# Placement of the first attention operand loads within the SP stream of the GLA phase

A Trainium2 kernel in raw Bass, reviewed for correctness before it was run.

## The reference

~~~python
import jax, jax.numpy as jnp
from jax import lax
import numpy as np
D_MODEL = 1024
BATCH = 1
SEQ = 2048
DEPTH = 1
DEC_BATCH = 1
DEC_SEQ = 64
PAST_LEN = 512
CHUNK = 64
Q_BLOCK = 128
MIX_WIDTH = D_MODEL
GLA_WIDTH = MIX_WIDTH // 2
GLA_HEADS = 4
GLA_DV = GLA_WIDTH // GLA_HEADS
GLA_DK = GLA_DV // 2
GLA_KEY = GLA_HEADS * GLA_DK
GATE_RANK = 16
GATE_NORM = 16.0
SB_WIDTH = MIX_WIDTH - GLA_WIDTH
SB_HEADS = 8
SB_HD = SB_WIDTH // SB_HEADS
D_FF = 4 * D_MODEL
EPS = 1e-6
SPLITS = (GLA_KEY, GLA_KEY, GLA_WIDTH, GLA_WIDTH, GATE_RANK, SB_WIDTH, SB_WIDTH, SB_WIDTH)
IN_COLS = sum(SPLITS)
SPLIT_IDX = [int(i) for i in np.cumsum(SPLITS)[:-1]]
kernel_name = 'gla_stickbreaking_hybrid_stream_step'
def rmsnorm(x, g):
    xf = x.astype(jnp.float32)
    return xf * lax.rsqrt(jnp.mean(xf * xf, axis=-1, keepdims=True) + EPS) * g.astype(jnp.float32)
def project(x, norm_g, w_in, w_a2, b_a2, q_g, k_g):
    B, T = x.shape[0], x.shape[1]
    xn = rmsnorm(x, norm_g).astype(x.dtype)
    proj = (xn @ w_in).astype(jnp.float32)
    gq, gk, gv, gate, alr, sq, sk, sv = jnp.split(proj, SPLIT_IDX, axis=-1)
    log_a = jax.nn.log_sigmoid(alr @ w_a2.astype(jnp.float32) + b_a2.astype(jnp.float32)) / GATE_NORM
    def heads(t, h):
        return t.reshape(B, T, h, -1).transpose(0, 2, 1, 3)
    gla = (heads(gq, GLA_HEADS) * GLA_DK ** -0.5, heads(gk, GLA_HEADS), heads(gv, GLA_HEADS), heads(log_a, GLA_HEADS))
    sb = (rmsnorm(sq.reshape(B, T, SB_HEADS, SB_HD), q_g),
          rmsnorm(sk.reshape(B, T, SB_HEADS, SB_HD), k_g),
          sv.reshape(B, T, SB_HEADS, SB_HD))
    return gla, sb, gate
def gla_chunk(S, inp):
    q, k, v, la = inp
    L = q.shape[2]
    b = jnp.cumsum(la, axis=2)
    causal = jnp.tril(jnp.ones((L, L), dtype=bool))
    diff = b[:, :, :, None, :] - b[:, :, None, :, :]
    decay = jnp.exp(jnp.where(causal[None, None, :, :, None], diff, -jnp.inf))
    scores = jnp.einsum('bhtd,bhsd,bhtsd->bhts', q, k, decay)
    o = jnp.einsum('bhts,bhsv->bhtv', scores, v) + jnp.einsum('bhtd,bhdv->bhtv', q * jnp.exp(b), S)
    b_end = b[:, :, -1:, :]
    S_new = jnp.exp(b_end[:, :, 0, :])[..., None] * S + jnp.einsum('bhsd,bhsv->bhdv', k * jnp.exp(b_end - b), v)
    return S_new, o
def gla_prompt(q, k, v, la):
    B, H, T, _ = q.shape
    n = T // CHUNK
    def chunks(t):
        return jnp.moveaxis(t.reshape(B, H, n, CHUNK, t.shape[-1]), 2, 0)
    S0 = jnp.zeros((B, H, GLA_DK, GLA_DV), jnp.float32)
    S, o = lax.scan(gla_chunk, S0, (chunks(q), chunks(k), chunks(v), chunks(la)))
    o = jnp.moveaxis(o, 0, 2).reshape(B, H, T, GLA_DV)
    return S, o
def sb_block(q, q_pos, k, v, k_pos):
    z = jnp.einsum('bqhd,bkhd->bhqk', q, k) * SB_HD ** -0.5
    mask = (k_pos[None, :] < q_pos[:, None])[None, None]
    log_beta = jax.nn.log_sigmoid(z)
    l = jnp.where(mask, jax.nn.log_sigmoid(-z), 0.0)
    c = lax.cumsum(l, axis=3, reverse=True) - l
    w = jnp.where(mask, jnp.exp(log_beta + c), 0.0)
    return jnp.einsum('bhqk,bkhd->bqhd', w, v)
def sb_prompt(q, k, v):
    B, T, H, d = q.shape
    nb = T // Q_BLOCK
    pos = jnp.arange(T)
    qb = jnp.moveaxis(q.reshape(B, nb, Q_BLOCK, H, d), 1, 0)
    starts = jnp.arange(nb) * Q_BLOCK
    out = lax.map(lambda a: sb_block(a[0], a[1] + jnp.arange(Q_BLOCK), k, v, pos), (qb, starts))
    return jnp.moveaxis(out, 0, 1).reshape(B, T, H, d)
def finish(x, o_gla, gate, o_sb, gla_norm_g, w_out, norm2_g, w_up, w_down):
    B, T = x.shape[0], x.shape[1]
    og = rmsnorm(o_gla, gla_norm_g).transpose(0, 2, 1, 3).reshape(B, T, GLA_WIDTH) * jax.nn.silu(gate)
    mix = jnp.concatenate([og, o_sb.reshape(B, T, SB_WIDTH)], axis=-1).astype(x.dtype)
    h = x + mix @ w_out
    u = rmsnorm(h, norm2_g).astype(x.dtype) @ w_up
    return h + jnp.square(jax.nn.relu(u)) @ w_down
def setup_inputs(seed: int = 0) -> dict:
    key = jax.random.key(seed)
    ks = jax.random.split(key, 20)
    f32 = jnp.float32
    nrm = lambda k, s, sc: jax.random.normal(k, s, f32) * sc
    return {
        'x_prompt': nrm(ks[0], (BATCH, SEQ, D_MODEL), 1.0),
        'x_sample': nrm(ks[1], (DEC_BATCH, DEC_SEQ, D_MODEL), 1.0),
        'cache_sb_k': nrm(ks[2], (DEPTH, DEC_BATCH, PAST_LEN, SB_HEADS, SB_HD), 1.0),
        'cache_sb_v': nrm(ks[3], (DEPTH, DEC_BATCH, PAST_LEN, SB_HEADS, SB_HD), 1.0),
        'state_gla': nrm(ks[4], (DEPTH, DEC_BATCH, GLA_HEADS, GLA_DK, GLA_DV), 0.5),
        'norm1_g': 1.0 + nrm(ks[5], (DEPTH, D_MODEL), 0.02),
        'w_in': nrm(ks[6], (DEPTH, D_MODEL, IN_COLS), D_MODEL ** -0.5),
        'w_a2': nrm(ks[7], (DEPTH, GATE_RANK, GLA_KEY), GATE_RANK ** -0.5),
        'b_a2': nrm(ks[8], (DEPTH, GLA_KEY), 0.1),
        'q_norm_g': 1.0 + nrm(ks[9], (DEPTH, SB_HD), 0.02),
        'k_norm_g': 1.0 + nrm(ks[10], (DEPTH, SB_HD), 0.02),
        'gla_norm_g': 1.0 + nrm(ks[11], (DEPTH, GLA_DV), 0.02),
        'w_out': nrm(ks[12], (DEPTH, MIX_WIDTH, D_MODEL), MIX_WIDTH ** -0.5),
        'norm2_g': 1.0 + nrm(ks[13], (DEPTH, D_MODEL), 0.02),
        'w_up': nrm(ks[14], (DEPTH, D_MODEL, D_FF), D_MODEL ** -0.5),
        'w_down': nrm(ks[15], (DEPTH, D_FF, D_MODEL), D_FF ** -0.5),
    }
def reference(x_prompt, x_sample, cache_sb_k, cache_sb_v, state_gla, norm1_g, w_in, w_a2, b_a2,
              q_norm_g, k_norm_g, gla_norm_g, w_out, norm2_g, w_up, w_down):
    dt = x_prompt.dtype
    xp, xs = x_prompt, x_sample
    kp_l, vp_l, sp_l, ks_l, vs_l, ss_l = [], [], [], [], [], []
    P = cache_sb_k.shape[2]
    for l in range(DEPTH):
        lw = (norm1_g[l], w_in[l], w_a2[l], b_a2[l], q_norm_g[l], k_norm_g[l])
        tail = (gla_norm_g[l], w_out[l], norm2_g[l], w_up[l], w_down[l])
        gla_in, (sq, sk, sv), gate = project(xp, *lw)
        S_p, o_g = gla_prompt(*gla_in)
        o_s = sb_prompt(sq, sk, sv)
        xp = finish(xp, o_g, gate, o_s, *tail)
        kp_l.append(sk.astype(dt))
        vp_l.append(sv.astype(dt))
        sp_l.append(S_p.astype(dt))
        T = xs.shape[1]
        gla_in, (sq, sk, sv), gate = project(xs, *lw)
        S_s, o_g = gla_chunk(state_gla[l].astype(jnp.float32), gla_in)
        k_all = jnp.concatenate([cache_sb_k[l].astype(jnp.float32), sk], axis=1)
        v_all = jnp.concatenate([cache_sb_v[l].astype(jnp.float32), sv], axis=1)
        o_s = sb_block(sq, P + jnp.arange(T), k_all, v_all, jnp.arange(P + T))
        xs = finish(xs, o_g, gate, o_s, *tail)
        ks_l.append(sk.astype(dt))
        vs_l.append(sv.astype(dt))
        ss_l.append(S_s.astype(dt))
    return (xp, xs, jnp.stack(kp_l), jnp.stack(vp_l), jnp.stack(sp_l), jnp.stack(ks_l), jnp.stack(vs_l), jnp.stack(ss_l))
_drawn_inputs = setup_inputs
def setup_inputs(seed=0):
    import zlib
    import numpy as np
    out = dict(_drawn_inputs(seed))
    spreads = {}
    factors = {'q_norm_g': 52.858, 'gla_norm_g': 6.638, 'norm2_g': 3.265}
    for name, (base, spread) in spreads.items():
        noise = np.random.default_rng([zlib.crc32(name.encode()), seed]).standard_normal(out[name].shape)
        drawn = base * np.exp(spread * noise) if base else spread * noise
        out[name] = __import__('jax').numpy.asarray(drawn.astype(out[name].dtype))
    for name, factor in factors.items():
        out[name] = (out[name] * factor).astype(out[name].dtype)
    return out
~~~

## The kernel before

This version passed the check below.

Parts that the change does not touch are left out, as marked.

~~~python
from contextlib import ExitStack
import concourse.bass as bass
from concourse import mybir
F32 = mybir.dt.float32
F32R = mybir.dt.float32r
ALU = mybir.AluOpType
ACT = mybir.ActivationFunctionType
AX = mybir.AxisListType
P = 128
D = 1024
KC = D // P
SEQ, DEC, PAST = 2048, 64, 512
TILES = SEQ // P + 1
ROWS = TILES * P
KEYS = SEQ + PAST + P
NEW_KEY_COL = SEQ + PAST
GLA_HEADS, DK, DV = 4, 64, 128
SB_HEADS, HD = 8, 64
RANK = 16
GATE_NORM = 16.0
D_FF = 4 * D
EPS = 1e-6
NEG = -(2.0 ** 100)
CHUNK = 64
LEVELS = (32, 16, 8, 4, 2, 1)
C_GQK, C_GV, C_GATE, C_ALR, C_SQ, C_SK, C_SV = 0, 512, 1024, 1536, 1552, 2064, 2576
GROUP_COLS = (C_SQ, C_SK, C_SV, C_GATE, C_GQK, C_GV)
NG = len(GROUP_COLS)
FULL_BLOCKS = 3
BT = 4
LAST_BT = TILES - FULL_BLOCKS * BT
class Pool:
# ... lines 33 to 42 left out
    def sb(self, name, shape, dt=F32):
        return self.ctx.enter_context(self.nc.sbuf_tensor(f"{self.tag}_{name}", shape, dt))
    def ps(self, name, shape, dt=F32):
        return self.ctx.enter_context(self.nc.psum_tensor(f"{self.tag}_{name}", shape, dt))
    def sem(self, name):
        self.semaphores.append(self.nc.alloc_semaphore(f"{self.tag}_{name}"))
# ... lines 49 to 66 left out
def phase_project(nc, x, cache_k, norm_g, w_in, w_a2, b_a2, qg, kg, ident, qT, kT, new_k, new_v, gqk, gv, sgate, la):
    with Pool(nc, "pj") as m:
# ... lines 69 to 98 left out
        NC = PAST // P
# ... lines 100 to 121 left out
        Q_, K_, V_, GATE_, LAST_ = 0, 1, 2, 3, 5
        TX_USES = 3 * BT + 2
        BANKS, RING = 4, 2
# ... lines 125 to 127 left out
        def _(sp):
# ... lines 129 to 157 left out
            def body(b, nt, last):
# ... lines 159 to 164 left out
                for n in range(len(items) + 2):
                    if n < len(items) and items[n][1] == 1:
                        g = items[n][0]
                        if g + 2 < NG:
                            load_w(b, g + 2)
                        elif not last:
                            load_w(b + 1, g + 2 - NG)
                    if n < len(items) and not last:
                        g, j = items[n]
                        if g == LAST_ - 1 and j >= BT - 2:
                            load_x(b + 1, j - (BT - 2))
                        if g == LAST_ and 1 <= j < 3:
                            load_x(b + 1, j + 1)
                    if 1 <= n <= len(items):
                        g, j = items[n - 1]
                        sample = last and j == nt - 1
                        row = b * BT + j
                        drained = b * NG * BT + n + BANKS
# ... lines 183 to 194 left out
                    if n >= 2:
                        g, j = items[n - 2]
                        if g <= K_:
                            q = g * nt + j
                            stop_at(sp, s_ev, (b * 2 * BT + q + 1) * 2 + RING, s_passed)
                            col = NEW_KEY_COL if g == K_ and last and j == nt - 1 else (b * BT + j) * P
                            sp.dma_start((qT, kT)[g][:, :, bass.ds(col, P)].rearrange("h p k -> p h k"),
                                         raw(stT[:, q % 2])).then_inc(s_sd[q % 2], 16)
# ... lines 203 to 207 left out
        def _(pool):
# ... lines 209 to 225 left out
            def body(b, nt, last):
# ... lines 227 to 229 left out
                for n in range(len(items) + 1):
# ... lines 231 to 242 left out
                    if n >= 1:
                        g, j = items[n - 1]
                        if g <= K_:
# ... lines 246 to 255 left out
                            pool.tensor_tensor(oo, nq[:, q % 2].rearrange("p (h d) -> p h d", d=HD),
                                               g64[:, g:g + 1].to_broadcast([P, SB_HEADS, HD]), ALU.mult).then_inc(s_qg, 1)
                    if n < len(items) and items[n][0] == LAST_ and not last:
                        inverse_rms(b + 1, items[n][1])
            blocks_loop(pool, body)
        @block.scalar
        def _(act):
# ... lines 263 to 304 left out
            def body(b, nt, last):
# ... lines 306 to 320 left out
                for n in range(len(items) + 2):
# ... lines 322 to 343 left out
                    if n >= 2:
                        g, j = items[n - 2]
                        if g <= K_:
# ... lines 347 to 349 left out
                            for a in range(2):
                                act.wait_ge(s_tT, 2 * c + a + 1 + RING)
                                act.activation(stT[:, q % 2, 4 * a:4 * a + 4, :],
                                               tT[:, a].rearrange("p (h k) -> p h k", k=P), ACT.Copy).then_inc(s_ev, 1)
                    if n < len(items) and items[n][1] == 0:
                        g = items[n][0]
                        if g + 1 < NG:
                            split_w(b, g + 1, nt)
                        elif not last:
                            split_w(b + 1, 0, BT)
                    if n < len(items) and not last:
                        g, j = items[n]
                        if (g, j) == (LAST_ - 1, BT - 1):
# ... lines 363 to 371 left out
        def _(dve):
# ... lines 373 to 402 left out
            def body(b, nt, last):
# ... lines 404 to 418 left out
                for n in range(len(items) + 1):
# ... lines 420 to 451 left out
                    if n >= 1:
                        g, j = items[n - 1]
                        if g <= K_:
# ... lines 455 to 457 left out
                            dve.tensor_tensor(stk[:, q % 2, :, 1, :], src.rearrange("p (h d) -> p h d", d=HD),
                                              raw(stk[:, q % 2, :, 0, :]), ALU.subtract).then_inc(s_ql, 1)
                    if n < len(items) and items[n][1] == 0:
                        g = items[n][0]
                        if g + 1 < NG:
                            split_w(b, g + 1)
                        elif not last:
                            split_w(b + 1, 0)
                    if n < len(items) and items[n][0] == LAST_ and not last:
                        j = items[n][1]
                        norm(b + 1, j)
# ... lines 469 to 472 left out
        def _(pe):
            pe.sem_inc(s_pj, BT)
            pe.sem_inc(s_tT, RING)
            pe.wait_ge(s_c, 96)
            pe.wait_ge(s_cs, 3)
            def transposes(b, j):
                pe.wait_ge(s_xn, b * BT + j + 1 + RING)
                for a in range(2):
                    pe.wait_ge(s_txf, b * TX_USES + 2 * j + a + 1)
                    for c in range(4):
                        k = 4 * a + c
                        mm = pe.transpose(tx[:, a, c * P:(c + 1) * P], xn[:, j % 2, k * P:(k + 1) * P], idt[:])
                    mm.then_inc(s_tx, 1)
            for j in range(BT - 1):
                transposes(0, j)
            pe.wait_ge(s_ckl, NC // 2)
            for n in range(2 * NC):
                t, a = n // 2, n % 2
                if t >= 1:
                    pe.wait_ge(s_cke, n - 1)
                for h in range(4):
                    mm = pe.transpose(tT[:, a, h * P:(h + 1) * P],
                                      raw(cks[:, t, 4 * a + h]).rearrange("p a d -> p (a d)"), idt[:])
                mm.then_inc(s_ckt, 1)
            pe.wait_ge(s_cke, 2 * NC)
            pe.wait_ge(s_wal, 1)
            def body(b, nt, last):
                for j in range(BT - 1, nt):
                    transposes(b, j)
                half = nt * P // 2
                for a in range(2):
                    if a == 0:
                        pe.wait_ge(s_txf, b * TX_USES + 2 * nt + RING)
                    for i, (w, xx) in enumerate(((wah, xh), (wah, xl), (wal, xh))):
                        for k in range(KC):
                            mm = pe.matmul(tx[:, a, 0:half], w[:, k, :], xx[:, k, a * half:(a + 1) * half],
                                           start=(i == 0 and k == 0), stop=(i == 2 and k == KC - 1))
                    mm.then_inc(s_tx, 1)
                for j in range(nt):
                    pe.wait_ge(s_txf, b * TX_USES + 2 * nt + RING + max(2, 1 + j))
                    pe.matmul(tx[:, j % 2, 0:256], alrT[0:RANK + 1, j * P:(j + 1) * P], wa2[0:RANK + 1, :],
                              start=True, stop=True).then_inc(s_tx, 1)
                items = slots(nt)
                for n in range(len(items) + 2):
                    if n < len(items):
                        g, j = items[n]
                        if j == 0:
                            pe.wait_ge(s_wl, b * 2 * NG + 2 * g + 2)
                        pe.wait_ge(s_bank, b * NG * BT + n + 1)
                        ts = slice(j * P, (j + 1) * P)
                        for i, (xx, w) in enumerate(((xh, wh), (xh, wl), (xl, wh))):
                            for k in range(KC):
                                mm = pe.matmul(pj[:, n % 4], xx[:, k, ts], w[:, g % 2, k, :],
                                               start=(i == 0 and k == 0), stop=(i == 2 and k == KC - 1))
                        mm.then_inc(s_pj, 1)
                        if g == LAST_ and j >= 1 and not last:
                            transposes(b + 1, j - 1)
                    if n >= 2:
                        g, j = items[n - 2]
                        if g <= K_:
                            q = g * nt + j
                            c = b * 2 * BT + q
                            pe.wait_ge(s_ql, c + 1)
                            for a in range(2):
                                pe.wait_ge(s_ev, 2 * c + a + 1)
                                for h in range(4):
                                    mm = pe.transpose(tT[:, a, h * P:(h + 1) * P],
                                                      raw(stk[:, q % 2, 4 * a + h]).rearrange("p a d -> p (a d)"), idt[:])
                                mm.then_inc(s_tT, 1)
            blocks_loop(pe, body)
NL = len(LEVELS)
DCOLS = (NL + 1) * P
SCOLS = NL * CHUNK + P
def right(ap, level):
    return ap.rearrange("p (n a l) -> p n a l", a=2, l=LEVELS[level])[:, :, 1, :]
def phase_gla(nc, gqk, gv, sgate, la, gla_g, state_in, ident, sum_mats, end_mat, score_mask, mix, new_state, pad_values, load_first):
    with Pool(nc, "gl") as m:
        idt = m.sb("idt", [P, P])
        ones = m.sb("ones", [P, DCOLS + P])
        am = m.sb("am", [P, DCOLS], F32R)
        ae = m.sb("ae", [P, P], F32R)
        mask = m.sb("mask", [P, SCOLS])
        gb = m.sb("gb", [P, GLA_HEADS, DV])
        half_pow = m.sb("half_pow", [P, GLA_HEADS])
        qk = m.sb("qk", [P, 2, 512])
        lat = m.sb("lat", [P, 2, 256])
        lah = m.sb("lah", [P, 2, 256], F32R)
        lal = m.sb("lal", [P, 2, 256], F32R)
        sg = m.sb("sg", [P, 2, 512])
        v = m.sb("v", [P, 2, 512])
        qkT = m.sb("qkT", [P, 2, 4, P])
        ex = m.sb("ex", [P, 2, 2, DCOLS])
        kx = m.sb("kx", [P, 2, 2, NL, P])
        qx = m.sb("qx", [P, 2, 2, NL, P])
        qb = m.sb("qb", [P, 2, 2, 3 * P])
        ken = m.sb("ken", [P, 2, 256])
        ke = m.sb("ke", [P, 2, 256])
        sm = m.sb("sm", [P, GLA_HEADS, SCOLS])
        st = m.sb("st", [P, 2, 2, 2, DV])
        o2 = m.sb("o2", [P, 512])
        ss4 = m.sb("ss4", [P, GLA_HEADS])
        ms4 = m.sb("ms4", [P, GLA_HEADS])
        r4 = m.sb("r4", [P, GLA_HEADS])
        on = m.sb("on", [P, 512])
        sgg = m.sb("sgg", [P, 3, 512])
        mo = m.sb("mo", [P, 2, 512])
        pt = m.ps("pt", [P, 512])
        pd = m.ps("pd", [P, 2, 512])
        pn = m.ps("pn", [P, 512])
        psc = m.ps("psc", [P, 2, 512])
        po = m.ps("po", [P, 512])
        pu = m.ps("pu", [P, 512])
        names = ("c", "cs", "tr", "trq", "trk", "d", "dx", "kx", "qx", "qb", "n", "nx", "ke", "sgg",
                 "ua", "st", "sc", "sm", "lv", "as", "lh", "ll", "o", "sq", "ss", "ms", "r", "on", "mo")
        (s_c, s_cs, s_tr, s_trq, s_trk, s_d, s_dx, s_kx, s_qx, s_qb, s_n, s_nx, s_ke, s_sgg,
         s_ua, s_st, s_sc, s_sm, s_lv, s_as, s_lh, s_ll, s_o, s_sq, s_ss, s_ms, s_r, s_on, s_mo) = [m.sem(n) for n in names]
        s_in, s_v, s_md = m.sems("in", 2), m.sems("v", 2), m.sems("md", 2)
        s_pass_sp, s_pass_pe, s_pass_pool = m.sem("pass_sp"), m.sem("pass_pe"), m.sem("pass_pool")
        s_am, s_vz, s_hin, s_hv = m.sem("am"), m.sem("vz"), m.sem("hin"), m.sem("hv")
        s_si, s_so, s_sp = m.sem("si"), m.sem("so"), m.sem("sp")
        block = m.block()
        LAST = TILES - 1
        def pipeline(eng, slot):
            slot(0, 0, (1,), False)
            slot(0, 1, (1, 2), False)
            with eng.Fori(0, (LAST - 2) // 2) as i:
                slot(i + 1, 0, (3, 1, 2), False)
                slot(i + 1, 1, (3, 1, 2), False)
            slot(LAST // 2, 0, (3, 1, 2), False)
            slot(LAST // 2, 1, (3, 2), True)
            slot(LAST // 2 + 1, 0, (3,), False)
        def before(h, p, n):
            q = p - n
            h = h + q // 2
            return h, q % 2, h * 2 + q % 2
        @block.sync
        def _(sp):
            sp.dma_start(idt[:], ident).then_inc(s_c, 16)
            sp.dma_start(ones[:, 0:DCOLS], sum_mats).then_inc(s_c, 16)
            sp.dma_start(ones[:, DCOLS:DCOLS + P], end_mat).then_inc(s_c, 16)
            sp.dma_start(mask[:], score_mask).then_inc(s_c, 16)
            for h in range(GLA_HEADS):
                sp.dma_start(gb[:, h], bcast_rows(gla_g, DV)).then_inc(s_c, 16)
            def load(h, p):
                t = h * 2 + p
                for dst, src in ((qk, gqk), (lat, la), (sg, sgate)):
                    sp.dma_start(dst[:, p], rows(src, t)).then_inc(s_in[p], 16)
            load(0, 0)
            load(0, 1)
            def slot(h, p, stages, sample):
                t = h * 2 + p
                if 1 in stages:
                    if 3 in stages:
                        sp.wait_ge(s_o, 4 * (t - 1))
                    sp.dma_start(v[:, p], rows(gv, t)).then_inc(s_v[p], 16)
                if sample:
                    sp.wait_ge(s_st, 4 * LAST)
                    ns = st[:, LAST % 2, 0]
                    sp.dma_start(new_state[0].rearrange("(a b) k v -> (b k) a v", b=2), ns).then_inc(s_so, 16)
                    sp.wait_ge(s_so, 16)
                    sp.dma_start(ns, state_in.rearrange("(a b) k v -> (b k) a v", b=2)).then_inc(s_si, 16)
                if 3 in stages:
                    h2, p2, t2 = before(h, p, 2)
                    sp.wait_ge(s_mo, t2 + 1)
                    sp.dma_start(mix[bass.ds(t2 * P, P), 0:512], mo[:, p2]).then_inc(s_md[p2], 16)
                if 1 in stages and 2 in stages and not (isinstance(h, int) and h * 2 + p >= LAST):
                    sp.wait_ge(s_qb, 2 * t)
                    sp.wait_ge(s_ke, t)
                    stop_at(sp, s_sgg, t, s_pass_sp)
                    h1, p1, t1 = before(h, p, -1)
                    load(h1, p1)
            sp.wait_ge(s_vz, 1)
            load_first(sp, s_hin, s_hv)
            pipeline(sp, slot)
            sp.wait_ge(s_hin, 80)
            sp.wait_ge(s_hv, 48)
            sp.wait_ge(s_st, 4 * LAST + 2)
            sp.dma_start(new_state[1].rearrange("(a b) k v -> (b k) a v", b=2), st[:, LAST % 2, 1]).then_inc(s_so, 16)
            sp.wait_ge(s_so, 32)
            sp.wait_ge(s_md[0], 16 * (TILES // 2 + 1))
            sp.wait_ge(s_md[1], 16 * (TILES // 2))
        @block.tensor
        def _(pe):
            pe.wait_ge(s_c, 128)
            pe.wait_ge(s_am, 2)
            def stage1(h, p):
                t = h * 2 + p
                pe.wait_ge(s_in[p], 48 * (h + 1))
                pe.wait_ge(s_trq, t)
                pe.wait_ge(s_trk, t)
                for c in range(4):
                    mm = pe.transpose(pt[:, c * P:(c + 1) * P], qk[:, p, c * P:(c + 1) * P], idt[:])
                mm.then_inc(s_tr, 1)
                pe.wait_ge(s_ll, t + 1)
                for a in range(2):
                    for i, (lo, hi) in enumerate(((0, 512), (512, DCOLS))):
                        pe.wait_ge(s_dx, 4 * t + 2 * a + i - 1 if a or i else 4 * t)
                        pe.matmul(pd[:, i, 0:hi - lo], lah[:, p, a * P:(a + 1) * P], am[:, lo:hi], start=True, stop=False)
                        pe.matmul(pd[:, i, 0:hi - lo], lal[:, p, a * P:(a + 1) * P], am[:, lo:hi],
                                  start=False, stop=True).then_inc(s_d, 1)
                pe.wait_ge(s_nx, t)
                pe.matmul(pn[:, 0:256], ae[:], lah[:, p, :], start=True, stop=False)
                pe.matmul(pn[:, 0:256], ae[:], lal[:, p, :], start=False, stop=True).then_inc(s_n, 1)
            def chunk_update(p, c):
                for hd in range(GLA_HEADS):
                    a, half = hd // 2, slice(64 * (hd % 2), 64 * (hd % 2) + 64)
                    tok = slice(CHUNK * c, CHUNK * c + CHUNK)
                    mm = pe.matmul(pu[half, a * DV:(a + 1) * DV], ke[tok, p, hd * DK:(hd + 1) * DK],
                                   v[tok, p, hd * DV:(hd + 1) * DV], start=True, stop=True)
                mm.then_inc(s_ua, 1)
            def scores(h, p, t, a):
                halves = (slice(0, 64), slice(64, 128))
                pe.wait_ge(s_sm, 4 * t + 2 * a)
                for i in range(NL):
                    for e, half in enumerate(halves):
                        pe.matmul(psc[:, e, i * CHUNK:(i + 1) * CHUNK], kx[half, p, a, i, :], right(qx[half, p, a, i, :], i),
                                  start=True, stop=True)
                for e, half in enumerate(halves):
                    pe.matmul(psc[:, e, NL * CHUNK:SCOLS], qkT[half, p, 2 + a, :], qkT[half, p, a, :],
                              start=True, stop=True).then_inc(s_sc, 1)
            def outputs(h, p, t, hd):
                a, half = hd // 2, slice(64 * (hd % 2), 64 * (hd % 2) + 64)
                dst = po[:, hd * DV:(hd + 1) * DV]
                pe.wait_ge(s_as, 4 * t + hd + 1)
                pe.wait_ge(s_o, 4 * t + hd)
                pe.matmul(dst, sm[:, hd, NL * CHUNK:SCOLS], v[:, p, hd * DV:(hd + 1) * DV], start=True, stop=False)
                pe.matmul(dst, qb[half, p, a, 0:P], st[half, p, 0, a], start=False, stop=False)
                pe.matmul(dst, qb[half, p, a, P:2 * P], st[half, p, 1, a], start=False, stop=True).then_inc(s_o, 1)
            def slot(h, p, stages, sample):
                if 2 in stages:
                    h1, p1, t = before(h, p, 1)
                    pe.wait_ge(s_kx, 2 * t + 1)
                    pe.wait_ge(s_qx, 2 * t + 1)
                    scores(h1, p1, t, 0)
                    pe.wait_ge(s_v[p1], 16 * (h1 + 1))
                    pe.wait_ge(s_ke, t + 1)
                    stop_at(pe, s_st, 4 * t, s_pass_pe)
                    chunk_update(p1, 0)
                    pe.wait_ge(s_kx, 2 * t + 2)
                    pe.wait_ge(s_qx, 2 * t + 2)
                    scores(h1, p1, t, 1)
                    stop_at(pe, s_st, 4 * t + 2, s_pass_pe)
                    chunk_update(p1, 1)
                if 1 in stages:
                    stage1(h, p)
                if 2 in stages:
                    pe.wait_ge(s_on, t)
                    pe.wait_ge(s_qb, 2 * t + 2)
                    if sample:
                        pe.wait_ge(s_si, 16)
                    for hd in range(GLA_HEADS):
                        outputs(h1, p1, t, hd)
            pipeline(pe, slot)
        @block.scalar
        def _(act):
            act.preload_act_table_set("natural_log_exp_and_others")
            act.wait_ge(s_c, 128)
            act.activation(am[:], ones[:, 0:DCOLS], ACT.Copy).then_inc(s_am, 1)
            act.activation(ae[:], ones[:, DCOLS:DCOLS + P], ACT.Copy).then_inc(s_am, 1)
            def slot(h, p, stages, sample):
                if 3 in stages:
                    h2, p2, t2 = before(h, p, 2)
                    act.wait_ge(s_o, 4 * (t2 + 1))
                    act.wait_ge(s_ss, t2)
                    act.activation(o2[:], po[:], ACT.Square).then_inc(s_sq, 1)
                if 1 in stages:
                    t = h * 2 + p
                    act.wait_ge(s_tr, t + 1)
                    if 3 in stages:
                        act.wait_ge(s_o, 4 * (t - 1))
                    act.activation(qkT[:, p, 0:2], pt[:, 0:2 * P].rearrange("p (c k) -> p c k", k=P), ACT.Copy,
                                   scale=DK ** -0.5).then_inc(s_trq, 1)
                    for a in range(2):
                        for i, (lo, hi) in enumerate(((0, 512), (512, DCOLS))):
                            act.wait_ge(s_d, 4 * t + 2 * a + i + 1)
                            act.activation(ex[:, p, a, lo:hi], pd[:, i, 0:hi - lo], ACT.Exp, scale=1.0 / GATE_NORM).then_inc(s_dx, 1)
                    act.wait_ge(s_n, t + 1)
                    act.activation(ken[:, p], pn[:, 0:256], ACT.Exp, scale=1.0 / GATE_NORM).then_inc(s_nx, 1)
            pipeline(act, slot)
        @block.vector
        def _(dve):
            dve.memset(pad_values, 0.0).then_inc(s_vz, 1)
            dve.memset(st[:, 0, 0], 0.0).then_inc(s_sp, 1)
            dve.memset(qb[:], 0.0).then_inc(s_sp, 1)
            dve.wait_ge(s_sp, 2)
            dve.wait_ge(s_c, 128)
            def new_states(h, p, t, c, sample):
                dve.wait_ge(s_ua, 2 * t + c + 1)
                for a in range(2):
                    src = st[:, p, c, a]
                    dst = st[:, p, 1, a] if c == 0 else st[:, 1 - p, 0, a]
                    end = NL * P + CHUNK * c + CHUNK - 1
                    dve.scalar_tensor_tensor(out=dst, in0=src, scalar=ex[:, p, a, end:end + 1], in1=pu[:, a * DV:(a + 1) * DV],
                                             op0=ALU.mult, op1=ALU.add).then_inc(s_st, 1)
            def masked(t, hd):
                dve.wait_ge(s_sc, 4 * t + hd + 1)
                if not isinstance(t, int) or t > 0:
                    dve.wait_ge(s_o, 4 * t + hd - 3)
                dve.tensor_tensor(sm[:, hd], psc[:, hd % 2], mask[:], ALU.mult).then_inc(s_sm, 1)
            def level_sums(t, pair):
                for i in range(NL):
                    for e in range(2):
                        hd = 2 * pair + e
                        if i == 0:
                            dve.wait_ge(s_sm, 4 * t + hd + 1)
                        else:
                            dve.wait_ge(s_lv, (t * 2 + pair) * 2 * (NL - 1) + 2 * (i - 1) + e + 1)
                        whole = sm[:, hd, NL * CHUNK:SCOLS]
                        part = sm[:, hd, i * CHUNK:(i + 1) * CHUNK].rearrange("p (n l) -> p n l", l=LEVELS[i])
                        dve.tensor_tensor(right(whole, i), right(whole, i), part, ALU.add).then_inc(s_as if i == NL - 1 else s_lv, 1)
            def slot(h, p, stages, sample):
                if 2 in stages:
                    h1, p1, t = before(h, p, 1)
                    if sample:
                        dve.wait_ge(s_si, 16)
                    masked(t, 0)
                    masked(t, 1)
                    new_states(h1, p1, t, 0, sample)
                if 3 in stages:
                    h2, p2, t2 = before(h, p, 2)
                    dve.wait_ge(s_sq, t2 + 1)
                    dve.tensor_reduce(ss4[:], o2[:].rearrange("p (h d) -> p h d", d=DV), AX.X, ALU.add).then_inc(s_ss, 1)
                if 2 in stages:
                    masked(t, 2)
                    masked(t, 3)
                    dve.wait_ge(s_st, 4 * t + 2)
                    new_states(h1, p1, t, 1, sample)
                    level_sums(t, 0)
                if 3 in stages:
                    dve.wait_ge(s_r, t2 + 1)
                    dve.wait_ge(s_mo, t2)
                    dve.tensor_tensor(on[:].rearrange("p (h d) -> p h d", d=DV), po[:].rearrange("p (h d) -> p h d", d=DV),
                                      r4[:].unsqueeze(2).to_broadcast([P, GLA_HEADS, DV]), ALU.mult).then_inc(s_on, 1)
                if 2 in stages:
                    level_sums(t, 1)
                if 1 in stages:
                    t = h * 2 + p
                    dve.wait_ge(s_tr, t + 1)
                    dve.wait_ge(s_trq, t + 1)
                    dve.tensor_copy(qkT[:, p, 2:4], pt[:, 2 * P:4 * P].rearrange("p (c k) -> p c k", k=P)).then_inc(s_trk, 1)
                    dve.wait_ge(s_trk, t + 1)
                    for a in range(2):
                        dve.wait_ge(s_dx, 4 * t + 2 * a + 2)
# ... lines 816 to 887 left out
def phase_attention(nc, operands, qT, kT, new_v, cache_v, ident, diag_mask, mix, w_out, wh, wl):
    units = [(p, *u) for p in range(2) for u in attention_units()]
    NU = len(units)
    LEAD = 4
# ... lines 892 to 894 left out
    NGR = first_group[NU]
    tiles_done = [sum(x[5] for x in units[:u]) for u in range(len(units) + 1)]
    NT = 2 * TILES
    with Pool(nc, "sb") as m:
# ... lines 899 to 926 left out
        def turns(eng, slot):
            def unit(s, last):
                return lambda k: s - k if 0 <= s - k and not (last and s - k >= NU) else None
            for s in range(LEAD):
                slot(0, s, unit(s, False))
# ... lines 932 to 968 left out
        def _(pe):
            pe.wait_ge(s_cr, 2)
            def logits(i, u):
# ... lines 972 to 976 left out
                for b in range((n + 3) // 4):
                    nb = min(4, n - 4 * b)
                    dst = z[:, u % 2, 512 * b:512 * b + nb * P]
                    keys = kt[:, p, (lo + 4 * b) * P:(lo + 4 * b + nb) * P]
                    masked = first and 4 * b + nb == n
                    pe.matmul(dst, qh[:, p, t * P:(t + 1) * P], keys, start=True, stop=False)
                    mm = pe.matmul(dst, ql[:, p, t * P:(t + 1) * P], keys, start=False, stop=not masked)
# ... lines 984 to 995 left out
            def values(i, u):
# ... lines 997 to 1003 left out
                for j, (g4, nb) in enumerate(groups[u]):
                    gi = first_group[u] + j
                    pe.wait_ge(s_wt, i * NGR + gi + 1)
                    for c in range(nb):
                        key = lo + 4 * g4 + c
                        mm = pe.matmul(po[:, tt % 2, 0:HD], wt[:, place(gi, 4, NGR), c * P:(c + 1) * P], v[:, p, key],
                                       start=(first and j == 0 and c == 0), stop=(last and 4 * g4 + c == n - 1))
                    mm.then_inc(s_pv, 1)
            def slot(i, s, u):
# ... lines 1013 to 1111 left out
def phase_output(nc, mix, x, wh, wl, norm_g, ident, h_out, hTh, hTl):
    with Pool(nc, "ot") as m:
# ... lines 1114 to 1147 left out
        def _(sp):
# ... lines 1149 to 1154 left out
            def slot(k, p, stages):
                t = k * 2 + p
                if "A" in stages and "B" in stages and not (isinstance(k, int) and t == TILES - 1):
                    _, p1, t1 = before(k, p, -1)
                    sp.wait_ge(s_a, t)
                    sp.dma_start(mi[:, p1], rows(mix, t1)).then_inc(s_m[p1], 16)
                if "B" in stages:
                    _, p1, t1 = before(k, p, 1)
                    sp.wait_ge(s_h, t1 + 1)
                    sp.dma_start(rows(h_out, t1), hb[:, p1]).then_inc(s_ho[p1], 16)
                    if "A" in stages and not (isinstance(k, int) and t == TILES - 1):
                        _, p2, t2 = before(k, p, -1)
                        sp.dma_start(xb[:, p2], rows(x, t2)).then_inc(s_x[p2], 16)
# ... lines 1168 to 1178 left out
        def _(pe):
            pe.wait_ge(s_c, 32)
            def slot(k, p, stages):
# ... lines 1182 to 1188 left out
                if "B" in stages:
                    k1, p1, t = before(k, p, 1)
                    pe.wait_ge(s_ml, t + 1)
                    if not isinstance(t, int) or t >= 2:
                        pe.wait_ge(s_h, t - 1)
                    for n in range(2):
                        for i, (mm_, ww) in enumerate(((mh, wh), (mh, wl), (ml, wh))):
                            for c in range(KC):
                                mm = pe.matmul(pp[:, p1, n * 512:(n + 1) * 512], mm_[:, p1, c], ww[:, n, c],
                                               start=(i == 0 and c == 0), stop=(i == 2 and c == KC - 1))
                    mm.then_inc(s_b, 1)
                if "C" in stages:
# ... lines 1201 to 1208 left out
        def _(act):
            act.preload_act_table_set("natural_log_exp_and_others")
            def slot(k, p, stages):
# ... lines 1212 to 1222 left out
                if "B" in stages:
                    k1, p1, t = before(k, p, 1)
                    act.wait_ge(s_h, t + 1)
                    if not isinstance(t, int) or t >= 2:
                        act.wait_ge(s_t, t - 1)
                    act.activation(hn[:, p1], hb[:, p1], ACT.Square, accum_out=ss[:, p1, 0:1]).then_inc(s_sq, 1)
# ... lines 1229 to 1263 left out
FG = 256
FC = FG // P
NFG = D_FF // FG
def phase_mlp(nc, hTh, hTl, h, w_up, w_down, y):
    NB = FULL_BLOCKS + 1
    nts = [BT] * FULL_BLOCKS + [LAST_BT]
    tokens = [BT * P] * FULL_BLOCKS + [BT * P + DEC]
    W = LAST_BT * P
    with Pool(nc, "ml") as m:
# ... lines 1273 to 1292 left out
        CRED = LAST_BT
# ... lines 1294 to 1302 left out
        def ahead(b, g, n):
            if isinstance(g, int):
                b, g = b + (g + n) // NFG, (g + n) % NFG
                return (b, g) if b < NB else None
# ... lines 1307 to 1359 left out
        def _(pe):
            def up(b, g, p):
                G = number(b, g)
# ... lines 1363 to 1366 left out
                for f in range(FC):
                    for i, (w, xx) in enumerate(((uh, xh), (uh, xl), (ul, xh))):
                        for c in range(KC):
                            if isinstance(g, int) and g == 0 and f == 0 and i == 1 and c == 0:
                                pe.wait_ge(s_lx[b % 2], 16 * (b // 2 + 1))
                            for bank, at, size in cuts:
                                mm = pe.matmul(pu[:, f, bank, 0:size], w[:, p, c, f * P:(f + 1) * P], xx[:, b % 2, c, at:at + size],
                                               start=(i == 0 and c == 0), stop=(i == 2 and c == KC - 1))
                    mm.then_inc(s_up, 1)
            def down(b, g, p):
                G = number(b, g)
                pe.wait_ge(s_dl, G + 1)
                pe.wait_ge(s_tl, (G + 1) * FC)
                for j in range(nts[b]):
                    pe.wait_ge(s_ya, tile_no(b, g, j) - 1 + CRED)
                    q = (p * nts[b] + j) % 2
                    for n in range(2):
                        for i, (tt, w) in enumerate(((th, dh), (th, dl), (tl, dh))):
                            for f in range(FC):
                                mm = pe.matmul(pd[:, q, n * 512:(n + 1) * 512], tt[:, p, f, j * P:(j + 1) * P],
                                               w[:, p, f, n * 512:(n + 1) * 512],
                                               start=(i == 0 and f == 0), stop=(i == 2 and f == FC - 1))
                    mm.then_inc(s_dn, 1)
            pe.wait_ge(s_hx[0], 16)
# ... lines 1391 to 1401 left out
        def _(act):
            act.preload_act_table_set("natural_log_exp_and_others")
            def split_up(b, g, p):
                G = number(b, g)
                act.wait_ge(s_ur, (G + 1) * 16)
                if not (isinstance(g, int) and b == 0 and g < 2):
                    act.wait_ge(s_up, (G - 1) * FC)
                act.activation(uh[:, p], ur[:], ACT.Copy).then_inc(s_uh, 1)
            def split_down(b, g, p):
                G = number(b, g)
                act.wait_ge(s_dr, (G + 1) * 16)
                if not (isinstance(g, int) and b == 0 and g == 0):
                    before_last(act, b, g)
                act.activation(dh[:, p], dr[:], ACT.Copy).then_inc(s_dh, 1)
            def before_last(eng, b, g):
                if isinstance(g, int) and g < 1:
                    eng.wait_ge(s_dn, tile_no(b - 1, NFG - 1, 0))
                else:
                    eng.wait_ge(s_dn, tile_no(b, g - 1, 0))
            def hidden(b, g, p):
                G = number(b, g)
# ... lines 1423 to 1429 left out
                for f in range(FC):
                    act.wait_ge(s_r, G * FC + f + 1)
                    if not (isinstance(g, int) and b == 0 and g < 2):
                        if f == 0:
                            before_last(act, b, g)
# ... lines 1435 to 1462 left out
        def _(dve):
# ... lines 1464 to 1471 left out
            def hidden(b, g, p):
                G = number(b, g)
# ... lines 1474 to 1512 left out
def layer(nc, x, ck, cv, state_in, norm1, w_in, w_a2, b_a2, qg, kg, gla_g, w_out, norm2, w_up, w_down,
          ident, diag_mask, sum_mats, end_mat, score_mask, y, new_k, new_v, new_state):
    def scratch(name, *shape):
        return nc.dram_tensor(name, shape, F32, kind="Internal").ap()
# ... lines 1517 to 1533 left out
def kernel(**inputs):
# ... lines 1535 to 1551 left out
    args = [nc.dram_tensor(name, a.shape, _mybir.dt.from_np(a.dtype), kind="ExternalInput").ap() for name, a in arrays.items()]
    outs = {"y": (SEQ + DEC, D), "new_k": (SEQ + DEC, 512), "new_v": (SEQ + DEC, 512), "new_state": (2, GLA_HEADS, DK, DV)}
    for name, shape in outs.items():
        args.append(nc.dram_tensor(f"out_{name}", shape, F32, kind="ExternalOutput").ap())
# ... lines 1556 to 1563 left out
~~~

## The change

The GLA phase also brings in the operands that the attention phase needs first. The change issues these loads from the sync engine's slot for the last token tile instead of ahead of the whole pipeline. The early GLA tiles then do not share the DMA engines with a bulk transfer that nobody needs yet, and the transfer can overlap the tail of the phase. The waits that drain the transfer at the end of the phase stay where they were.

~~~diff
--- before.py
+++ after.py
@@ -640,10 +640,11 @@
                     sp.wait_ge(s_ke, t)
                     stop_at(sp, s_sgg, t, s_pass_sp)
                     h1, p1, t1 = before(h, p, -1)
                     load(h1, p1)
-            sp.wait_ge(s_vz, 1)
-            load_first(sp, s_hin, s_hv)
+                if isinstance(h, int) and h * 2 + p == LAST:
+                    sp.wait_ge(s_vz, 1)
+                    load_first(sp, s_hin, s_hv)
             pipeline(sp, slot)
             sp.wait_ge(s_hin, 80)
             sp.wait_ge(s_hv, 48)
             sp.wait_ge(s_st, 4 * LAST + 2)
~~~

## The check

The check is the build for the chip, then a run in the instruction-level simulator with its race detector on. The run must end, and the outputs must be finite and agree with the reference within bounds. The ways it can end:

A. it passes
B. a data race: two accesses to the same memory (SBUF, PSUM or DRAM) that nothing orders, a PSUM bank conflict among them
C. a semaphore race: a wait that different increments can meet, or an increment or clear that is not ordered with a wait and can change what the wait sees
D. deadlock or hang: instructions wait on each other for ever, whether the build finds the cycle, the simulator stops, or the run times out
E. NaN or inf turns up in an output or on the way
F. wrong values: finite, but they differ from the reference by more than the check allows
G. a read of memory that was never written or still holds another tile's data, or an access out of bounds
H. the build refuses the kernel: no space, an operand or instruction that the hardware rules do not allow, or a check of the builder such as low-precision accumulation
I. the chip stops the program with an error

## The review, before the run

**How often the moved block is emitted.** This is the first risk. `TILES` is 17, so `LAST` is 16.

- `pipeline` emits `slot(0, 0)`, `slot(0, 1)`, a `Fori` of `(LAST - 2) // 2` = 7 trips, `slot(8, 0)`, `slot(8, 1)` and `slot(9, 0)`.
- For the Python-integer slots, `h * 2 + p` is 0, 1, 16, 17 and 18. Only `slot(8, 0, (3, 1, 2), False)` equals `LAST`.
- Inside the `Fori`, `h` is a loop value, so `isinstance(h, int)` is false and nothing is emitted. The neighbouring `load` guard already relies on that test.
- The block is therefore emitted once, outside the loop. It is indented under `slot` and not under the guard that skips `load` on the last tile.

**Completion counts.** `s_hin` must reach 80 (five DMAs) and `s_hv` 48 (three). One call to `load_first` gave these totals before, and one call gives them now. `sp.wait_ge(s_hin, 80)` and `sp.wait_ge(s_hv, 48)` still follow `pipeline(sp, slot)`. The loads are drained before the phase ends and attention starts. Each wait asks for the full total, so no partial completion of several DMAs can satisfy it early.

**Memset against load.** DVE's first instruction is `dve.memset(pad_values, 0.0).then_inc(s_vz, 1)`. The `sp.wait_ge(s_vz, 1)` moved together with the load and still stands directly before it, so the pad write is ordered before any DMA into the value buffer. `s_vz` has one increment and one wait in the code shown.

**Was the early wait protecting anything else?** It ordered SP only after the pad memset.
- The first `load` calls came before it and write `qk`, `lat` and `sg`.
- `st` is touched by SP only after `sp.wait_ge(s_st, 4 * LAST)`.
- `v` reuse is held by `s_o`, and `mo` reads by `s_mo`.

None of these leaned on `s_vz`.

**Deadlock.** DVE reaches the `s_vz` increment without any wait, so SP cannot block there. `load_first` comes after SP has issued the last tile's `v` load and the mix store for tile 14. It precedes the sample slot's wait for `s_st` 64. PE and DVE reach 64 using inputs that SP has already issued. The sample slot's state exchange follows in program order with its own `s_so` and `s_si` waits. The bulk load can delay the `state_in` transfer, which costs time but forms no cycle.

**Buffers in flight.** The destinations are attention operands passed in from outside. They were already written while the GLA pool was live, so an overlap with GLA buffers would have broken the earlier version. No visible GLA engine reads them. The sources appear to be projection scratch, `new_v` and `cache_v`, and visible GLA code writes none of these. It writes only `mix`, `new_state` and on-chip tiles.

**Other semaphores.** The order of `stop_at(sp, s_sgg, t, s_pass_sp)` against the loads is unchanged. The last tile never reaches that branch, so the credit counts stay the same. `s_in`, `s_v`, `s_md`, `s_so` and `s_si` keep their counts.

**Build and numerics.** There is no new tensor, shape, dtype or engine. `LAST`, `load_first`, `s_hin`, `s_hv` and `s_vz` are all in the enclosing scope when `pipeline(sp, slot)` runs. The transferred bytes are identical.

**Least trusted place.** The body of `load_first` and the GLA Pool stream are not shown. If an engine there waited on `s_hin` or `s_hv` early in the pipeline, the move would hang it. The drain of both semaphores by SP at the end suggests they serve only as completion counts. The operand layout also suggests plain loads: `qT` and `kT` are already stored as high and low parts, so no conversion step should depend on them here.

Chances: A 94%, B 2%, C 1%, D 2%, E 0.2%, F 0.3%, G 0.3%, H 0.1%, I 0.1%.

Forecast: A.

## The result

The version passed the check.

## An earlier try

An earlier version of this change deadlocked:

~~~text
DeadlockException: Deadlock detected!
simulate(): machine quiescent with 5 timeline(s) still parked — deadlock:
  core 0 I-4250: parked on SemWait { wait: SyncWait { sync_type: semaphore, id: 140, ant_name: Some("gl_hin"), wait_mode: sem_ge_imm, wait_value: Some(80), wait_reg: None }, receive_overhead_ns: 0 }
  core 0 I-5664: parked on SemWait { wait: SyncWait { sync_type: semaphore, id: 97, ant_name: Some("barrier_Pool_Activation_PE_DVE_SP_release"), wait_mode: sem_ge_imm, wait_value: Some(1), wait_reg: None }, receive_overhead_ns: 4 }
  core 0 I-5666: parked on SemWait { wait: SyncWait { sync_type: semaphore, id: 97, ant_name: Some("barrier_Pool_Activation_PE_DVE_SP_release"), wait_mode: sem_ge_imm, wait_value: Some(1), wait_reg: None }, receive_overhead_ns: 12 }
  core 0 I-5668: parked on SemWait { wait: SyncWait { sync_type: semaphore, id: 97, ant_name: Some("barrier_Pool_Activation_PE_DVE_SP_release"), wait_mode: sem_ge_imm, wait_value: Some(1), wait_reg: None }, receive_overhead_ns: 11 }
[cut]
~~~

From that version to this one:

~~~diff
--- before.py
+++ after.py
@@ -635,19 +635,19 @@
                     h2, p2, t2 = before(h, p, 2)
                     sp.wait_ge(s_mo, t2 + 1)
                     sp.dma_start(mix[bass.ds(t2 * P, P), 0:512], mo[:, p2]).then_inc(s_md[p2], 16)
                 if 1 in stages and 2 in stages and not (isinstance(h, int) and h * 2 + p >= LAST):
                     sp.wait_ge(s_qb, 2 * t)
                     sp.wait_ge(s_ke, t)
                     stop_at(sp, s_sgg, t, s_pass_sp)
                     h1, p1, t1 = before(h, p, -1)
                     load(h1, p1)
-                if isinstance(h, int) and h * 2 + p == LAST - 1:
+                if isinstance(h, int) and h * 2 + p == LAST:
                     sp.wait_ge(s_vz, 1)
                     load_first(sp, s_hin, s_hv)
             pipeline(sp, slot)
             sp.wait_ge(s_hin, 80)
             sp.wait_ge(s_hv, 48)
             sp.wait_ge(s_st, 4 * LAST + 2)
             sp.dma_start(new_state[1].rearrange("(a b) k v -> (b k) a v", b=2), st[:, LAST % 2, 1]).then_inc(s_so, 16)
             sp.wait_ge(s_so, 32)
             sp.wait_ge(s_md[0], 16 * (TILES // 2 + 1))
~~~

## Why

The move holds because the new condition is true for exactly one slot that is expanded as plain Python, and the earlier try shows what happens when it is true for none.

**Emission.** `pipeline` calls `slot` with integer `h` five times.
- `slot(0, 0)` and `slot(0, 1)` are tiles 0 and 1.
- `slot(LAST // 2, 0)` is `slot(8, 0)`, tile 16, and `slot(8, 1)` gives 17.
- `slot(9, 0)` gives 18.

The `Fori` has `(LAST - 2) // 2` = 7 trips. With `h = i + 1` running from 1 to 7 it covers tiles 2 to 15. In there `h` is a loop value, so `isinstance(h, int)` is false and the block is left out. The condition `h * 2 + p == LAST` therefore emits `load_first` once, in `slot(8, 0)`.

**The earlier try decides this.** It tested `h * 2 + p == LAST - 1`, which is tile 15. That tile is the second half of the last `Fori` trip and is never an integer slot, so `load_first` was never emitted. SP ran through `pipeline(sp, slot)` and came to `sp.wait_ge(s_hin, 80)`. The tool reports exactly that wait: `gl_hin` with `wait_value: Some(80)`.

The message does not name the engine; the only printed wait for that value is SP's, after the whole pipeline. There is no holder ahead of it in code order, because no printed instruction of that program increments `s_hin` once the call is not emitted. The other three printed timelines are parked on `barrier_Pool_Activation_PE_DVE_SP_release`. They had left the phase and were waiting at the barrier that SP could not reach. This is a missing producer and not a cycle. The only printed difference to the passing version is `LAST - 1` against `LAST`.

**Counts.** The drains `sp.wait_ge(s_hin, 80)` and `sp.wait_ge(s_hv, 48)` did not move, and one call to `load_first` met them before the change. One call meets them again, and the run ended. Two emissions would bring twice the increments and a second transfer into the same buffers (not run).

**Indentation.** The block stands beside the guarded `load`, not inside it. That guard ends in `not (isinstance(h, int) and h * 2 + p >= LAST)`, which is false at tile 16. Four spaces deeper, the block would never be emitted, and SP would stop at the same `gl_hin` wait (not run).

**Pad memset.** `dve.memset(pad_values, 0.0).then_inc(s_vz, 1)` is DVE's first instruction. `sp.wait_ge(s_vz, 1)` moved with the load and still precedes it directly. DVE waits for nothing before that increment, so SP cannot block there.

**Order against the sample state.** In `slot(8, 0)` SP first issues tile 16's `v` load and the `mix` store of tile 14, then the bulk loads. Only the following `slot(8, 1)` waits for `s_st` 64. Every input that PE and DVE need to reach 64 is issued by then. In the code shown SP does not wait for the bulk loads until after the pipeline, so no printed semaphore wait lets them hold up that chain.

**Not settled.** The body of `load_first` is left out. The race detector found no unordered access in this placement, but the run does not show what each DMA moves. The fifth parked timeline of the earlier try is cut from the message. No timing is shown, so whether the later placement saves time is open.

## On a chip

The pass says nothing about how long the bulk loads delay the `state_in` transfer that SP issues after them. The Trainium skill's page "DMA: Bandwidth & Descriptors" says that all issuing queues share the same 16 DMA engines, and that only the full semaphore count means the data has landed. The two drains ask for totals that one call reaches; that these are its full totals is likely but not shown, since the body of `load_first` is left out. Speed on the chip rests on nothing shown.

## The review in hindsight

The review was right, and its first step decided it: "For the Python-integer slots, `h * 2 + p` is 0, 1, 16, 17 and 18. Only `slot(8, 0, (3, 1, 2), False)` equals `LAST`." The same list, set against `LAST - 1`, predicts the earlier try's hang without a run, since 15 is not in it. Noting that the block is not under the guard that skips `load` closed the other way to lose the emission.

One small point is the ranking. The review gave the least trust to the body of `load_first` and to a possible early waiter on `s_hin` or `s_hv`. The passing run rules out such a waiter blocking this placement. The part that had actually failed in this change was the tile number in the condition. The review checked it, but did not say how narrow it is: the value one lower, `LAST - 1`, emits nothing and leaves the final drain without a producer.

## What to carry to other kernels

When work is moved under a condition on a trip number, list the values for which that condition is evaluated as plain Python, and which tiles belong to a device loop instead. A condition that names a tile inside the loop, joined by `and` with an `isinstance(h, int)` test, emits nothing where `h` is a loop value, and in this case the fault was reported only when the simulator ran. Then match each remaining wait on the moved work's semaphores with emitted increments: here a wait with no producer appeared as one timeline parked on it while the other printed ones stood at a barrier.
